# A change to a kernel

A Trainium2 kernel in raw Bass. Each change is traced through the code before it is run; then its result is given, and at the end why.

## The inputs

From the reference program:

~~~python
D_MODEL = 1024
BATCH = 1
SEQ = 512
DEPTH = 1
DEC_BATCH = 1
DEC_SEQ = 32
PAST_LEN = 1024
CHUNK = 64
D_MIX = D_MODEL
D_MLSTM = D_MIX // 2
D_RET = D_MIX - D_MLSTM
H_M = 4
H_R = 4
DH_M = D_MLSTM // H_M
DH_R = D_RET // H_R
D_FF = ((8 * D_MODEL // 3 + 255) // 256) * 256
D_IN = 4 * D_MLSTM + 4 * D_RET + 2 * H_M
ROPE_BASE = 10000.0
EPS = 1e-6
GN_EPS = 1e-5
LOG_GAMMA = np.log(1.0 - 2.0 ** (-5.0 - np.arange(H_R))).astype(np.float32)
kernel_name = "hymba_mlstm_retention_macaron_stream_step"
_drawn_inputs = setup_inputs
def setup_inputs(seed: int = 0) -> dict:
    key = jax.random.key(seed)
    ks = jax.random.split(key, 24)
    nrm = jax.random.normal
    gain = lambda k, d: 1.0 + 0.02 * nrm(k, (DEPTH, d), jnp.float32)
    b_gates = jnp.concatenate([
        0.1 * nrm(ks[10], (DEPTH, H_M), jnp.float32),
        jnp.linspace(3.0, 6.0, H_M, dtype=jnp.float32)[None, :] + 0.1 * nrm(ks[11], (DEPTH, H_M), jnp.float32)], axis=-1)
    return {
        "x_prompt": nrm(ks[0], (BATCH, SEQ, D_MODEL), jnp.float32),
        "x_sample": nrm(ks[1], (DEC_BATCH, DEC_SEQ, D_MODEL), jnp.float32),
        "state_mlstm_C": 0.1 * nrm(ks[2], (DEPTH, DEC_BATCH, H_M, DH_M, DH_M), jnp.float32),
        "state_mlstm_n": 0.1 * nrm(ks[3], (DEPTH, DEC_BATCH, H_M, DH_M), jnp.float32),
        "state_mlstm_m": 0.5 * nrm(ks[4], (DEPTH, DEC_BATCH, H_M), jnp.float32),
        "state_ret_R": 0.1 * nrm(ks[5], (DEPTH, DEC_BATCH, H_R, DH_R, DH_R), jnp.float32),
        "g_ffn1": gain(ks[6], D_MODEL),
        "w_ffn1_gate": nrm(ks[7], (DEPTH, D_MODEL, D_FF), jnp.float32) * D_MODEL ** -0.5,
        "w_ffn1_up": nrm(ks[8], (DEPTH, D_MODEL, D_FF), jnp.float32) * D_MODEL ** -0.5,
        "w_ffn1_down": nrm(ks[9], (DEPTH, D_FF, D_MODEL), jnp.float32) * D_FF ** -0.5,
        "g_mix": gain(ks[12], D_MODEL),
        "w_in": nrm(ks[13], (DEPTH, D_MODEL, D_IN), jnp.float32) * D_MODEL ** -0.5,
        "b_gates": b_gates,
        "g_gn_mlstm": gain(ks[14], D_MLSTM),
        "g_gn_ret": gain(ks[15], D_RET),
        "w_out": nrm(ks[16], (DEPTH, D_MIX, D_MODEL), jnp.float32) * D_MIX ** -0.5,
        "g_ffn2": gain(ks[17], D_MODEL),
        "w_ffn2_gate": nrm(ks[18], (DEPTH, D_MODEL, D_FF), jnp.float32) * D_MODEL ** -0.5,
        "w_ffn2_up": nrm(ks[19], (DEPTH, D_MODEL, D_FF), jnp.float32) * D_MODEL ** -0.5,
        "w_ffn2_down": nrm(ks[20], (DEPTH, D_FF, D_MODEL), jnp.float32) * D_FF ** -0.5,
        "g_final": 1.0 + 0.02 * nrm(ks[21], (D_MODEL,), jnp.float32),
    }
def setup_inputs(seed=0):
    import zlib
    import numpy as np
    out = dict(_drawn_inputs(seed))
    spreads = {}
    factors = {'g_ffn1': 3.336, 'g_gn_mlstm': 8.0, 'g_gn_ret': 7.545, 'g_ffn2': 8.0, 'g_final': 2.743}
    for name, (base, spread) in spreads.items():
        noise = np.random.default_rng([zlib.crc32(name.encode()), seed]).standard_normal(out[name].shape)
        drawn = base * np.exp(spread * noise) if base else spread * noise
        out[name] = __import__('jax').numpy.asarray(drawn.astype(out[name].dtype))
    for name, factor in factors.items():
        out[name] = (out[name] * factor).astype(out[name].dtype)
    return out
~~~

## The kernel

This version passes the check below. Parts that the changes do not touch are left out, as marked.

~~~python
from contextlib import ExitStack
import numpy as np
import concourse.bass as bass
from concourse import mybir
ALU = mybir.AluOpType
ACT = mybir.ActivationFunctionType
F32 = mybir.dt.float32
F32R = mybir.dt.float32r
P = 128
H = 4
EPS = 1e-6
GN_EPS = 1e-5
# ... lines 13 to 15 left out
def shape_tables(tp, ts):
# ... lines 17 to 32 left out
    assert table.shape == (P, 2 * t + 8 * P + 8)
    return table
def hybrid_trunk_step(nc, x_prompt, x_sample, state_mlstm_C, state_mlstm_n, state_mlstm_m, state_ret_R,
# ... lines 36 to 39 left out
    TP, D = x_prompt.shape[1], x_prompt.shape[2]
    TS = x_sample.shape[1]
    T = TP + TS
    TH = T // 2
    DT = D // P
    F = w_ffn1_gate.shape[2]
    FT = F // P
    NC = TP // P
    CH = [slice(c * P, (c + 1) * P) for c in range(NC)] + [slice(TP, T)]
    V1 = P + 1
    assert D == 8 * P and T % 2 == 0 and TH <= 512 and TP == 512 and TS == 32
    STD = 4
    PAIRS = (range(0, 8), range(8, 18))
    FC, F0 = (12, FT - 12), (0, 12)
    DOWN_K = [[(0, 6), (6, 12)], [(0, 5), (5, FT - 12)]]
    UNITS_F, TILES_F = 2 * STD + 4 * DT, 2 * STD + 2 * DT
    U_F1 = 0
    U_GATE = U_F1 + UNITS_F
    U_IN = U_GATE + 1
    U_OUT = U_IN + 8 * H
    U_F2 = U_OUT + DT
    U_END = U_F2 + UNITS_F
# ... lines 62 to 67 stand in the diff
    LAST_COLS = [slice(2 * P, T), slice(0, 2 * P)]
    END_CHUNKS = [(2, 3, NC), (0,), (1,)]
    END_COLS = [slice(2 * P, T), slice(0, P), slice(P, 2 * P)]
    STEP_OF = {c: step for step, chunks in enumerate(END_CHUNKS) for c in chunks}
    DVE_COLS, ACT_COLS = slice(0, 5 * P), slice(5 * P, D)
    RAW = 4
    T_F1 = 0
    T_GATE = T_F1 + TILES_F
    T_IN = T_GATE + 1
    T_OUT = T_IN + 8 * H
    T_F2 = T_OUT + DT
    T_STD = (T_F1, T_F2)
    T_DOWN = [[t + 2 * STD + DT * c for c in range(2)] for t in T_STD]
    def down_unit(s):
        for n in range(2):
            for c in range(2):
                if U_DOWN[n][c] <= s < U_DOWN[n][c] + 2 * DT:
                    return n, c, s - U_DOWN[n][c]
# ... lines 86 to 105 left out
    with ExitStack() as ctx:
        at = {"next": -(-nc.sbuf_base // 32) * 32}
        def sb(name, shape, dt=F32):
            handle = nc.alloc_sbuf_tensor_at(name, shape, dt, offset=at["next"])
            at["next"] += -(-int(np.prod(shape[1:])) * 4 // 32) * 32
            return handle
        def sem(name):
            return ctx.enter_context(nc.semaphore(name))
        xT = sb("xT", [P, DT, T])
# ... lines 115 to 120 left out
        sq_sum, ident = sum_ident[:, 0:T], sum_ident[:, T:T + P]
# ... lines 122 to 125 left out
        w_gates = sb("w_gates", [P, DT, 2 * H])
        row_small = sb("row_small", [H, 16])
        G_FFN1, G_MIX, G_FFN2, G_FINAL, G_GN = (DT * n for n in range(5))
        xg_region = at["next"]
        xg_hi = sb("xg_hi", [P, DT, T], F32R)
        xg_lo = sb("xg_lo", [P, DT, T], F32R)
        xg_end = at["next"]
        at["next"] = xg_region
        y_tok = sb("y_tok", [P, NC + 1, D])
        x_gain = sb("x_gain", [P, 2, T])
        rms_tok = sb("rms_tok", [P, 2, NC + 1])
        rms_bias = sb("rms_bias", [P, NC + 1])
        assert at["next"] <= xg_end
        at["next"] = stage_region = xg_end
        x_tok = sb("x_tok", [P, NC + 1, D])
        gain_rows = sb("gain_rows", [5 * DT, P])
        x_squared = sb("x_squared", [P, D])
# ... lines 143 to 148 stand in the diff
        h_lo = sb("h_lo", [P, FC[0], T], F32R)
        gate_n = sq
        h_f = sb("h_f", [P, T])
        x_op_hi = sb("x_op_hi", [P, 3, KH, TH], F32R)
        x_op_lo = sb("x_op_lo", [P, 3, KH, TH], F32R)
        w_src = sb("w_src", [P, BLOCKS - 1, KH, P])
        kept_region = at["next"]
        kept = sb("kept", [P, 2, 4, TH])
        pair_gate = sq, rstd
        pair_h = h_f, sq_sum
        ffn_end = at["next"]
        at["next"] = kept_region + 4 * TH * 4
        gate_s = sb("gate_s", [P, T])
        gate_r = sb("gate_r", [P, T])
        assert at["next"] <= ffn_end
        at["next"] = xg_region
        x_late_hi = sb("x_late_hi", [P, 4, KH, TH], F32R)
        x_late_lo = sb("x_late_lo", [P, 4, KH, TH], F32R)
        assert at["next"] <= xg_end
        at["next"] = h_region + STD * T * 4
        x_hat = sb("x_hat", [P, DT, T])
        assert at["next"] <= h_region + FC[0] * T * 4
        at["next"] = h_region + (FC[0] + STD) * T * 4
        x_sum = sb("x_sum", [P, 4, KH, TH])
        assert at["next"] <= h_region + 2 * FC[0] * T * 4
# ... lines 174 to 184 left out
        assert at["next"] <= y_ret_end
# ... lines 186 to 212 left out
        assert at["next"] <= after_y_f
# ... lines 214 to 223 left out
        assert at["next"] <= nc.sbuf_usable_end, (at["next"], nc.sbuf_usable_end, ffn_end, mixer_end)
# ... lines 225 to 231 left out
        dense = [ctx.enter_context(nc.psum_tensor(f"dense{n}", [P, 2, 512], F32)) for n in range(2)]
        X = ctx.enter_context(nc.psum_tensor("core_banks", [P, 4, 512], F32))
# ... lines 234 to 246 left out
        def last_turn(c):
            return X[0:TS, 3, 0:P] if c == NC else X[:, 3, CH[c]] if c == 1 else X[:, 2, CH[c]]
# ... lines 249 to 280 left out
        x_loaded = [sem(f"x_loaded{c}") for c in range(NC + 1)]
        x_end_loaded = sem("x_end_loaded")
        gains_loaded = sem("gains_loaded")
        quarter_loaded = [[sem(f"quarter_loaded{n}_{q}") for q in range(2)] for n in range(2)]
        quarter_hi = [sem(f"quarter_hi{n}") for n in range(2)]
        quarter_lo = [sem(f"quarter_lo{n}") for n in range(2)]
        ones_ready = sem("ones_ready")
        consts_ready = sem("consts_ready")
        gains_ready = sem("gains_ready")
        gains_moved = sem("gains_moved")
        w_loaded = [sem(f"w_loaded{n}") for n in range(RAW)]
        gates_loaded = sem("gates_loaded")
        gate_slots_zeroed = sem("gate_slots_zeroed")
        w_hi_ready = sem("w_hi_ready")
        w_lo_ready = sem("w_lo_ready")
        unit_done = sem("unit_done")
        x_moved = sem("x_moved")
        x_taken = sem("x_taken")
        x_taken_act = sem("x_taken_act")
# ... lines 300 to 305 stand in the diff
        xg_hi_ready = sem("xg_hi_ready")
        xg_lo_ready = sem("xg_lo_ready")
        norm_sums = sem("norm_sums")
        norm_root = sem("norm_root")
        rstd_ready = sem("rstd_ready")
        silu_ready = sem("silu_ready")
        silu_scaled = sem("silu_scaled")
        h_hi_ready = sem("h_hi_ready")
        h_lo_ready = sem("h_lo_ready")
        table_loaded = sem("table_loaded")
        mixer_consts = sem("mixer_consts")
        state_loaded = sem("state_loaded")
        bm_hi_ready = sem("bm_hi_ready")
        bm_split_ready = sem("bm_split_ready")
        gates_biased = sem("gates_biased")
        gates_ln = sem("gates_ln")
        gate_rows_ready = sem("gate_rows_ready")
        gate_cols_moved = sem("gate_cols_moved")
# ... lines 324 to 380 left out
        pool_step = sem("pool_step")
        def chained(eng, s):
            count = [0]
            def link(ins):
                count[0] += 1
                ins.then_inc(s, 1)
                eng.wait_ge(s, count[0])
            return link
        def w_rows(w):
            return w[0].rearrange("(k p) n -> p k n", p=P)
        block = ctx.enter_context(nc.Block())
        @block.sync
        def _(sp):
            def load_x(c):
                if c == NC - 1:
                    sp.dma_start(x_tok[:, c, 0:D // 2], x_prompt[0, CH[c], 0:D // 2]).then_inc(x_loaded[c], 16)
                    sp.dma_start(x_tok[:, c, D // 2:D], x_prompt[0, CH[c], D // 2:D]).then_inc(x_end_loaded, 16)
# ... lines 398 to 404 stand in the diff
            load_x(2)
            def load_quarter(u, q):
                k = slice(q * DT // 4, (q + 1) * DT // 4)
                sp.dma_start(w_raw[:, u, k, :], w_rows((w_ffn1_gate, w_ffn1_up)[u])[:, k, 0:P]).then_inc(quarter_loaded[u][q], 16)
            load_quarter(0, 0)
            load_x(3)
            load_quarter(1, 0)
            load_quarter(0, 1)
            load_quarter(1, 1)
            sp.dma_start(w_raw[:, 0, DT // 2:DT, :], w_rows(w_ffn1_gate)[:, DT // 2:DT, 0:P]).then_inc(w_loaded[0], 16)
            sp.dma_start(w_raw[:, 1, DT // 2:DT, :], w_rows(w_ffn1_up)[:, DT // 2:DT, 0:P]).then_inc(w_loaded[1], 16)
            sp.dma_start(row_small[:, 0:1], b_gates[0, 0:H].rearrange("(h a) -> h a", a=1)).then_inc(gates_loaded, 16)
            sp.dma_start(row_small[:, 1:2], b_gates[0, H:2 * H].rearrange("(h a) -> h a", a=1)).then_inc(gates_loaded, 16)
            sp.dma_start(row_small[:, 2:3], state_mlstm_m[0, 0].rearrange("(h a) -> h a", a=1)).then_inc(gates_loaded, 16)
            def load(i, s, step, source, nk):
                if s >= RAW:
                    sp.wait_ge(w_lo_ready, s - RAW + 1 + step * i)
                sp.dma_start(w_raw[:, s % RAW, 0:nk, :], source).then_inc(w_loaded[s % RAW], 16)
            def load_pair(n, p, w):
# ... lines 424 to 427 left out
                for o, view in blocks:
                    if p - 2 in PAIRS[p >= PAIRS[1][0]]:
                        sp.wait_ge(block_lo, BLOCKS * (P_ - 2) + o + 1)
                    elif e == 0:
                        if p == 0:
                            sp.wait_ge(unit_done, U_STD[n] + 1)
                        else:
                            sp.wait_ge(block_lo, BLOCKS * (P_ - 2) + o + 1)
                    else:
                        sp.wait_ge(w_lo_ready, units_before(n, 0 if p == 1 else 1))
                    sp.dma_start(source(e, o), view).then_inc(block_loaded[e][o], 16)
            def load_down(n, c, u, w):
# ... lines 440 to 442 left out
                if u < RAW:
                    P_ = pair_index(n, PAIRS[c][-1])
                    sp.wait_ge(block_lo, BLOCKS * P_ + (2, BLOCKS, 6, 6)[s % RAW])
                load(0, s, 0, w[:, F0[c] + a:F0[c] + b, j * P:(j + 1) * P], b - a)
            def ffn(n, w_gate, w_up, w_down):
                gate_v, up_v, down_v = w_rows(w_gate), w_rows(w_up), w_rows(w_down)
                for u in range(0 if n else 2, 2 * STD):
                    load(0, U_STD[n] + u, 0, (gate_v, up_v)[u % 2][:, :, (u // 2) * P:(u // 2 + 1) * P], DT)
                    if n == 0 and u == 3:
                        sp.dma_start(w_gates[:, :, :], w_rows(w_in)[:, :, 8 * H * P:8 * H * P + 2 * H]).then_inc(gates_loaded, 16)
# ... lines 453 to 462 left out
            for h in range(2 * H):
# ... lines 464 to 466 left out
                if h == 0:
                    sp.wait_ge(unit_done, U_GATE)
                    sp.dma_start(table[:, :], tables[:, :]).then_inc(table_loaded, 16)
                    sp.dma_start(state_in[:, 0:H, 0:P], state_mlstm_C[0, 0].rearrange("h d e -> d h e")).then_inc(state_loaded, 16)
                    sp.dma_start(state_in[:, H:2 * H, 0:P], state_ret_R[0, 0].rearrange("h d e -> d h e")).then_inc(state_loaded, 16)
                    for hh in range(H):
                        sp.dma_start(state_in[:, hh, P:V1], state_mlstm_n[0, 0, hh].rearrange("(d a) -> d a", a=1)).then_inc(state_loaded, 16)
# ... lines 474 to 476 left out
            sp.wait_ge(states_ready, 2 * H)
            stores = 0
            for state, C_out, n_out, R_out in ((state_p, C_prompt, n_prompt, R_prompt), (state_s, C_sample, n_sample, R_sample)):
                sp.dma_start(C_out[0, 0].rearrange("h d e -> d h e"), state[:, 0:H, 0:P]).then_inc(stored, 16)
                sp.dma_start(R_out[0, 0].rearrange("h d e -> d h e"), state[:, H:2 * H, 0:P]).then_inc(stored, 16)
                for hh in range(H):
                    sp.dma_start(n_out[0, 0, hh].rearrange("(d a) -> d a", a=1), state[:, hh, P:V1]).then_inc(stored, 16)
                stores += 2 + H
            for out_m, t in ((m_prompt, M_OUT), (m_sample, M_OUT + 1)):
                sp.dma_start(out_m[0, 0].rearrange("(h a) -> h a", a=1), row_small[:, t:t + 1]).then_inc(stored, 16)
                stores += 1
            sp.wait_ge(stored, 16 * stores)
            ffn(1, w_ffn2_gate, w_ffn2_up, w_ffn2_down)
            for c in (2, 3, NC, 0, 1):
                sp.wait_ge(y_done[c], 1 if c >= 2 else 2)
                if c < NC:
                    sp.dma_start(y_prompt[0, CH[c], :], y_tok[:, c, :]).then_inc(stored, 16)
                else:
                    sp.dma_start(y_sample[0, :, :], y_tok[0:TS, c, :]).then_inc(stored, 16)
            sp.wait_ge(stored, 16 * (stores + NC + 1))
        @block.tensor
        def _(pe):
# ... lines 499 to 524 left out
            def tile_free(t, i=0, step=0):
                if t < 2:
                    pe.wait_ge(x_taken, len(X_BY_DVE) - 2 * (1 - t))
# ... lines 528 to 530 left out
            def norm_sums_of(n):
                if n:
                    pe.wait_ge(sq_added, DT * n)
                else:
                    pe.wait_ge(x_rstd_ready, 1)
                    out = whole(X[:, 0:2, :])
                    for c in range(NC + 1):
                        n_c = P if c < NC else TS
                        last = nc.tensor.transpose(out[:, CH[c]], x_rstd[0:n_c, c:c + 1].broadcast_to([n_c, P]), ident[0:n_c, 0:n_c])
# ... lines 540 to 658 left out
            def turn_out(i, j):
# ... lines 660 to 663 left out
                for c in range(NC):
                    nc.tensor.transpose(X[:, b, CH[c]], x_gain[:, j % 2, CH[c]], ident[:, :])
                nc.tensor.transpose(X[0:TS, b + 1, 0:P], x_gain[:, j % 2, TP:T], ident[:, :]).then_inc(out_turned, 1)
# ... lines 667 to 688 left out
            def column_sums(out, source, chunks):
                for c in chunks:
                    n = P if c < NC else TS
                    last = nc.tensor.matmul(out[0:n, c:c + 1], source[:, CH[c]], ones[:, 0:1], start=True, stop=True)
                return last
            def turn_last(step):
# ... lines 695 to 697 left out
                for c in END_CHUNKS[step]:
                    last = nc.tensor.transpose(last_turn(c), x_gain[:, j % 2, CH[c]], ident[:, :])
# ... lines 700 to 702 left out
                    pe.wait_ge(last_summed, 1)
                else:
                    pe.wait_ge(rms_bias_ready, 1)
                    pe.wait_ge(sq_ready, DT * 3 + step)
                if step == 2:
                    pe.wait_ge(final_root, 1)
                column_sums(final_sum(step)[:, SUM_AT[step]:SUM_AT[step] + NC + 1], sq, END_CHUNKS[step]).then_inc(final_sums, 1)
            def turn_dummies(n):
                for _ in range(n):
                    nc.tensor.transpose(X[:, 1, 0:P], ident[:, :], ident[:, :])
            pe.wait_ge(ones_ready, 1)
            for _ in range(WARM_UP):
                nc.tensor.matmul(X[:, 1, 0:P], ones[:, :], ones[:, :], start=True, stop=True)
            pe.wait_ge(consts_ready, 2)
            for c, half in X_PIECES:
                if (c, half) == (2, 0):
                    pe.wait_ge(gains_loaded, 16 * 6)
# ... lines 720 to 728 stand in the diff
                    for k in range(DT // 2):
                        j = half * DT // 2 + k
# ... lines 731 to 736 stand in the diff
                return projected(h, what)[:, cols]
            def step_scores(h):
                if h >= H:
                    pe.wait_ge(rotated, 2 * (h - H) + 2)
                pe.wait_ge(evicted, T_IN + 4 * h + 3)
                if h:
                    pe.wait_ge(normed, h)
                    pe.wait_ge(normed_act, h)
                else:
                    pe.wait_ge(past_ready, 1)
                if h:
                    pe.wait_ge(y_ready, h)
                for c in range(NC):
                    nc.tensor.transpose(X[:, 0, CH[c]], p(h, 1, CH[c]), ident[:, :])
                for c in range(NC):
                    nc.tensor.transpose(X[:, 1, CH[c]], p(h, 2, CH[c]), ident[:, :])
                nc.tensor.transpose(X[:, 2, 0:P], sample_block(h, 1), ident[:, :])
                nc.tensor.transpose(X[:, 2, P:2 * P], sample_block(h, 2), ident[:, :])
                for c in range(NC):
                    nc.tensor.matmul(X[:, 3, CH[c]], p(h, 1, CH[c]), p(h, 0, CH[c]), start=True, stop=True)
                nc.tensor.matmul(X[:, 2, 2 * P:2 * P + TS], sample_block(h, 1), p(h, 0, CH[NC]),
# ... lines 758 to 780 left out
            def step_turn(h):
# ... lines 782 to 784 left out
                for c in range(NC):
                    nc.tensor.transpose(flat[:, CH[c]], o_tok[:, c, :], ident[:, :])
                nc.tensor.transpose(flat[:, TP:TP + P], o_tok[:, NC, :], ident[:, :]).then_inc(turned, 1)
# ... lines 788 to 794 left out
            def gate_columns():
                pe.wait_ge(gate_rows_ready, 1)
                for c in range(NC):
                    nc.tensor.transpose(X[:, 2, c * 64:(c + 1) * 64], row_cols[:, CH[c]], ident[0:64, 0:64])
                nc.tensor.transpose(X[0:TS, 2, NC * 64:(NC + 1) * 64], row_cols[:, TP:T], ident[0:64, 0:64])
# ... lines 800 to 857 left out
        def _(act):
            link = chained(act, act_step)
# ... lines 860 to 878 left out
            def square(j, norm):
                act.wait_ge(sq_added, DT * (norm - 1) + j)
                nc.scalar.activation(sq[:, :], xT[:, j, :], ACT.Square).then_inc(sq_ready, 1)
            def normed_hi(i, j, t, g, step):
# ... lines 883 to 885 left out
                nc.scalar.activation(xg_hi[:, j + step * i, :], xT[:, j + step * i, :], ACT.Copy,
                                     scale=gains[:, bass.ds(g + j + step * i, 1)]).then_inc(xg_hi_ready, 1)
            def root(n):
# ... lines 889 to 892 left out
                nc.scalar.activation(rstd[:, :].rearrange("p (a b) -> p a b", a=2), X[:, 0:2, 0:TH], ACT.Sqrt, scale=1.0 / D,
# ... lines 894 to 932 left out
            def copy_product(n, p, o):
                e, P_ = p % 2, pair_index(n, p)
                act.wait_ge(product_done, BLOCKS * P_ + o + 1)
                nc.scalar.activation(kept[:, e, KEPT.index(o), :], pair_banks(e)[BANK[o]], ACT.Copy).then_inc(product_copied, 1)
# ... lines 937 to 1005 left out
            def down(n, c):
                for j in range(DT):
# ... lines 1008 to 1023 left out
                    else:
# ... lines 1025 to 1028 left out
                        nc.scalar.activation(x_gain[:, j % 2, :], xT[:, j, :], ACT.Copy,
                                             scale=gains[:, G_FINAL + j:G_FINAL + j + 1]).then_inc(x_gained, 1)
            def last_times_gain(step):
# ... lines 1032 to 1034 left out
                nc.scalar.activation(x_gain[:, (DT - 1) % 2, cols], xT[:, DT - 1, cols], ACT.Copy,
                                     scale=gains[:, G_FINAL + DT - 1:G_FINAL + DT]).then_inc(x_gained, 1)
            def last_root(step):
                act.wait_ge(final_sums, step + 1)
                if step:
# ... lines 1040 to 1042 left out
                    last = nc.scalar.activation(rms_tok[:, 0, c:c + 1], final_sum(step)[:, a:a + 1], ACT.Sqrt, scale=1.0 / D,
                                                bias=rms_bias[:, c:c + 1])
                else:
                    nc.scalar.activation(rms_tok[:, 0, 2:4], final_sum(0)[:, 2:4], ACT.Sqrt, scale=1.0 / D, bias=eps[:, :])
                    last = nc.scalar.activation(rms_tok[0:TS, 0, NC:NC + 1], final_sum(0)[0:TS, NC:NC + 1], ACT.Sqrt, scale=1.0 / D,
# ... lines 1048 to 1054 left out
            def last_part():
                last_times_gain(0)
                last_root(0)
                scale_chunk(3, slice(0, D))
                act.wait_ge(early_sums, 1)
                nc.scalar.activation(rms_bias[:, 0:2], final_sum(1)[:, EARLY_SUM:EARLY_SUM + 2], ACT.Identity, scale=1.0 / D, bias=eps[:, :])\
                    .then_inc(rms_bias_ready, 1)
                last_times_gain(1)
                last_root(1)
                last_times_gain(2)
                last_root(2)
                scale_chunk(0, ACT_COLS)
                scale_chunk(1, ACT_COLS)
            for n, g in enumerate((g_ffn1, g_mix, g_ffn2)):
                nc.scalar.dma_start(gain_rows[n * DT:(n + 1) * DT, :], g[0].rearrange("(k p) -> k p", p=P)).then_inc(gains_loaded, 16)
            nc.scalar.dma_start(gain_rows[G_FINAL:G_FINAL + DT, :], g_final.rearrange("(k p) -> k p", p=P)).then_inc(gains_loaded, 16)
            nc.scalar.dma_start(gain_rows[G_GN:G_GN + H, :], g_gn_mlstm[0].rearrange("(k p) -> k p", p=P)).then_inc(gains_loaded, 16)
            nc.scalar.dma_start(gain_rows[G_GN + H:G_GN + 2 * H, :], g_gn_ret[0].rearrange("(k p) -> k p", p=P)).then_inc(gains_loaded, 16)
            act.wait_ge(consts_ready, 2)
            link(nc.scalar.activation(unused[:, :], eps[:, :], ACT.Square))
            def square_x(n, c):
                act.wait_ge(x_loaded[c], 16)
                if c == NC - 1:
# ... lines 1078 to 1085 stand in the diff
            act.wait_ge(gains_moved, 1)
            nc.scalar.activation(gains[:, :], X[:, 3, 0:5 * DT], ACT.Copy).then_inc(gains_ready, 1)
            act.wait_ge(x_moved, X_PIECES.index(X_BY_ACT) + 1)
            c, half = X_BY_ACT
            a = half * DT // 2
            nc.scalar.activation(xT[:, a:a + DT // 2, CH[c]], dense[c % 2][:, half, :].rearrange("p (k d) -> p k d", d=P), ACT.Copy)\
                .then_inc(x_taken_act, 1)
            def quarter_to_hi(u, q):
                k = slice(q * DT // 4, (q + 1) * DT // 4)
                act.wait_ge(quarter_loaded[u][q], 16)
                nc.scalar.activation(w_hi[:, u, k, :], w_raw[:, u, k, :], ACT.Copy).then_inc(quarter_hi[u], 1)
            quarter_to_hi(0, 0)
            for j in range(DT):
                act.wait_ge(x_taken, len(X_BY_DVE) - (j < DT // 2))
                if j == DT // 2:
                    act.wait_ge(x_taken_act, 1)
                normed_hi(0, j, None, G_FFN1, 0)
                if j == 0:
# ... lines 1104 to 1111 left out
            for n, c in enumerate(X_ORDER[-2:]):
                square_x(len(X_ORDER) - 2 + n, c)
# ... lines 1114 to 1145 left out
            def step_weights(h):
# ... lines 1147 to 1149 left out
                for c in range(NC + 1):
                    n = P if c < NC else TS
                    last = nc.scalar.activation(weights[0:n, CH[c]], weights_arg[0:n, CH[c]], ACT.Exp,
# ... lines 1153 to 1157 left out
                for c in range(NC + 1):
                    if h:
                        source = row_all[:, h % 2, CH[c]]
                    else:
                        source = X[:, 2, CH[c]] if c < NC else X[:, 3, 0:TS]
                    last = nc.scalar.activation(past[:, CH[c]], source, ACT.Exp, bias=m_prev_all[:, h, c:c + 1])
# ... lines 1164 to 1167 left out
            link(nc.scalar.activation(unused[:, :], eps[:, :], ACT.Exp))
            act.wait_ge(gates_biased, 1)
            link(nc.scalar.activation(rows[:, E_ROW, :], rows[:, F_ROW, :], ACT.Abs))
            link(nc.scalar.activation(rows[:, LF_ROW, :], rows[:, E_ROW, :], ACT.Exp, scale=-1.0))
            nc.scalar.activation(rows[:, E_ROW, :], rows[:, LF_ROW, :], ACT.Ln, bias=ones[0:H, 0:1]).then_inc(gates_ln, 1)
            link(nc.scalar.activation(unused[:, :], eps[:, :], ACT.Exp))
# ... lines 1174 to 1215 left out
        def _(dve):
            link = chained(dve, dve_step)
# ... lines 1218 to 1230 left out
            def normed_lo(i, j, norm, g, step):
                dve.wait_ge(xg_hi_ready, DT * norm + j + 1 + step * i)
                nc.vector.scalar_tensor_tensor(
                    xg_lo[:, j + step * i, :], xT[:, j + step * i, :], gains[:, bass.ds(g + j + step * i, 1)],
# ... lines 1235 to 1261 left out
            def sum_t2(n, p):
# ... lines 1263 to 1267 left out
                nc.vector.tensor_tensor(source(e, 2), source(e, 1), source(e, 5), ALU.add).then_inc(pair_summed, 1)
            def sum_t4(n, p):
# ... lines 1270 to 1272 left out
                nc.vector.tensor_tensor(source(e, 6), source(e, 2), source(e, 3), ALU.add).then_inc(pair_summed, 1)
# ... lines 1274 to 1293 left out
            def make_x_hat(n, norm, j):
                g = (G_FFN1, None, G_FFN2)[norm] + j
                nc.vector.scalar_tensor_tensor(x_hat[:, j, :], xT[:, j, :], gains[:, g:g + 1], rstd[:, :], ALU.mult, ALU.mult)\
                    .then_inc(x_made, 1)
            def make_x_sum(n, k):
                x11, x12, x21, x22 = (x_source(0), x_source(3), x_hat[:, 0:KH, TH:T], x_source(6))
                a, b, op = ((x21, x22, ALU.subtract), (x11, x_source(1), ALU.add), (x11, x21, ALU.add),
# ... lines 1301 to 1303 left out
            def gate_first(n, p, Q):
# ... lines 1305 to 1309 left out
                nc.vector.tensor_tensor(pair_gate[0][:, 0:TH], pair_banks(0)[2], kept[:, 0, 0, :], ALU.add).then_inc(pair_gate_made, 1)
            def gate_second(n, p):
                dve.wait_ge(product_copied, 4 * pair_index(n, p) + 4)
                nc.vector.tensor_tensor(pair_gate[1][:, TH:T], kept[:, 0, 3, :], kept[:, 0, 1, :], ALU.add).then_inc(pair_gate_made, 1)
# ... lines 1314 to 1317 left out
            def up_first(n, p):
# ... lines 1319 to 1325 left out
                nc.vector.tensor_tensor(pair_h[0][:, 0:TH], pair_banks(1)[2], kept[:, 1, 0, :], ALU.add).then_inc(pair_up_taken, 1)
# ... lines 1327 to 1330 left out
            def up_second(n, p):
                dve.wait_ge(product_copied, 4 * pair_index(n, p) + 4)
                nc.vector.tensor_tensor(pair_h[1][:, TH:T], kept[:, 1, 3, :], kept[:, 1, 1, :], ALU.add)
# ... lines 1334 to 1456 left out
            def down(n, c, norm):
                for j in range(DT):
# ... lines 1459 to 1471 left out
                    if n and c and j == DT - 1:
# ... lines 1473 to 1475 left out
                        scale_last(2, slice(0, D))
                        scale_last(NC, slice(0, D))
# ... lines 1478 to 1490 left out
                    nc.vector.tensor_tensor(sq[:, :], xT[:, j, :], xT[:, j, :], ALU.mult).then_inc(sq_ready, 1)
                    if n == 0 and j == DT - 1:
                        dve.wait_ge(sq_ready, DT)
                        nc.vector.tensor_tensor(sq_sum[:, :], sq_sum[:, :], sq[:, :], ALU.add).then_inc(sq_added, 1)
# ... lines 1495 to 1498 left out
            def add_residual(s, unit_step, i, j, tile, factor, step):
                dve.wait_ge(unit_done, s + 1 + unit_step * i)
                x = split_cols(xT[:, j + step * i, :])
                nc.vector.scalar_tensor_tensor(x, halves(tile), factor, x, ALU.mult, ALU.add).then_inc(evicted, 1)
            def last_residual(step, tile):
# ... lines 1504 to 1506 left out
                nc.vector.scalar_tensor_tensor(xT[:, j, cols], tile[:, part, a:a + cols.stop - cols.start], 0.5, xT[:, j, cols],
                                               ALU.mult, ALU.add).then_inc(last_part_taken, 1)
                dve.wait_ge(last_part_taken, step + 1)
                dve.wait_ge(sq_added, DT * 3 - 1)
                nc.vector.tensor_tensor(sq[:, cols], xT[:, j, cols], xT[:, j, cols], ALU.mult).then_inc(sq_ready, 1)
                if step == 0:
                    dve.wait_ge(sq_ready, DT * 3)
                    nc.vector.tensor_tensor(sq[:, cols], sq[:, cols], sq_sum[:, cols], ALU.add).then_inc(last_summed, 1)
# ... lines 1515 to 1524 left out
                if NC in chunks:
                    last = nc.vector.tensor_copy(y_tok[0:TS, NC, j * P:(j + 1) * P], last_turn(NC))
                last.then_inc(out_taken, 1)
                dve.wait_ge(final_root, step + 1)
                last = nc.vector.reciprocal(rms_tok[:, 1, a:b], rms_tok[:, 0, a:b])
                if NC in chunks:
                    last = nc.vector.reciprocal(rms_tok[0:TS, 1, NC:NC + 1], rms_tok[0:TS, 0, NC:NC + 1])
                last.then_inc(final_rstd, 1)
            def scale_last(c, cols):
                n = P if c < NC else TS
                dve.wait_ge(final_rstd, STEP_OF[c] + 1)
                dve.wait_ge(out_taken, DT + STEP_OF[c])
                nc.vector.tensor_scalar(y_tok[0:n, c, cols], y_tok[0:n, c, cols], rms_tok[0:n, 1, c:c + 1], None, ALU.mult)\
                    .then_inc(y_done[c], 1)
            for c, half in X_BY_DVE:
                dve.wait_ge(x_moved, X_PIECES.index((c, half)) + 1)
                if c < NC:
                    tiles = dense[c % 2][:, half, :].rearrange("p (k d) -> p k d", d=P)
# ... lines 1543 to 1550 stand in the diff
                nc.vector.tensor_tensor(w_lo[:, u, k, :], w_raw[:, u, k, :], w_hi[:, u, k, :].bitcast(F32), ALU.subtract)\
                    .then_inc(quarter_lo[u], 1)
            quarter_to_lo(0, 0)
            for j in range(DT):
                normed_lo(0, j, 0, G_FFN1, 0)
                if j == 0:
                    quarter_to_lo(1, 0)
                if j == 1:
                    quarter_to_lo(0, 1)
                    quarter_to_lo(1, 1)
                if j == 3:
                    for u in range(2):
# ... lines 1563 to 1570 stand in the diff
                    return nc.vector.tensor_tensor(split_cols(out), halves(bank_of(t)), split_cols(rstd[:, :]), ALU.mult)
                return nc.vector.scalar_tensor_tensor(split_cols(out), halves(bank_of(t)), scale, split_cols(rstd[:, :]),
                                                      ALU.mult, ALU.mult)
            def take_rotated(t, n):
                if n:
                    dve.wait_ge(rotated, n)
                else:
                    dve.wait_ge(tables_scaled, 1)
                tile = halves(bank_of(t))
                nc.vector.tensor_tensor(split_cols(rot[:, 0, :]), tile, split_cols(table[:, COS:COS + T]), ALU.mult)
                for a, b in ((0, 64), (64, 0)):
                    last = nc.vector.tensor_tensor(split_cols(rot[a:a + 64, 1, :]), tile[b:b + 64],
                                                   split_cols(table[b:b + 64, SIN:SIN + T]), ALU.mult)
                last.then_inc(evicted, 1)
            def gate_rows_start():
                dve.wait_ge(unit_done, U_GATE + 1)
                tile = halves(bank_of(T_GATE))
                nc.vector.tensor_tensor(split_cols(rows[:, I_ROW, :]), tile[0:H], split_cols(rstd[0:H, :]), ALU.mult)
# ... lines 1589 to 1594 left out
                nc.vector.scalar_tensor_tensor(rows[:, I_ROW, :], rows[:, I_ROW, :], row_small[:, 0:1], rows[:, E_ROW, :],
                                               ALU.add, ALU.add)
                nc.vector.scalar_tensor_tensor(rows[:, F_ROW, :], rows[:, F_ROW, :], row_small[:, 1:2], rows[:, LF_ROW, :],
                                               ALU.add, ALU.add).then_inc(gates_biased, 1)
                nc.vector.tensor_scalar(row_small[:, M_PREV:M_PREV + 1], row_small[:, 2:3], 0.0, None, ALU.mult)
                nc.vector.tensor_copy(row_small[:, M_PREV + NC:M_PREV + NC + 1], row_small[:, 2:3])
            def gate_rows_end():
                dve.wait_ge(gates_ln, 1)
                r = lambda n, cols=slice(0, T): rows[:, n, cols]
                link(nc.vector.scalar_tensor_tensor(r(LF_ROW), r(F_ROW), 0.0, r(E_ROW), ALU.min, ALU.subtract))
                nc.vector.tensor_tensor_scan(r(M_ROW, slice(0, TP)), r(LF_ROW, slice(0, TP)), r(I_ROW, slice(0, TP)), 0.0,
                                             ALU.add, ALU.max)
                nc.vector.tensor_tensor_scan(r(M_ROW, CH[NC]), r(LF_ROW, CH[NC]), r(I_ROW, CH[NC]), row_small[:, 2:3],
                                             ALU.add, ALU.max)
                for c in range(NC + 1):
                    n = P if c < NC else TS
                    last = nc.vector.tensor_tensor_scan(r(B_ROW, CH[c]), ones[0:H, 0:n], r(LF_ROW, CH[c]), 0.0, ALU.mult, ALU.add)
                link(last)
# ... lines 1613 to 1640 left out
            def step_states(h):
# ... lines 1642 to 1644 left out
                add = lambda c: X[:, 0 if c < 3 else 1, (c % 3) * V1:(c % 3 + 1) * V1]
                def kept(c, n):
                    if h < H:
                        return past[:, CH[c].stop - 1:CH[c].stop]
                    return float(np.exp(LOG_GAMMA[h - H] * np.float32(n)))
                sample_in = state_in[:, h, :]
                nc.vector.scalar_tensor_tensor(state_s[:, h, :], sample_in, kept(NC, TS), X[:, 1, V1:2 * V1], ALU.mult, ALU.add)
                link(nc.vector.tensor_copy(chain[:, 0, :], add(0)))
                for c in range(1, NC):
                    out = chain[:, c, :] if c < NC - 1 else state_p[:, h, :]
                    last = nc.vector.scalar_tensor_tensor(out, chain[:, c - 1, :], kept(c, P), add(c), ALU.mult, ALU.add)
                    if c < NC - 1:
                        link(last)
                last.then_inc(states_ready, 1)
            def step_norm(h):
# ... lines 1660 to 1670 left out
                link(last)
# ... lines 1672 to 1677 left out
                link(last)
                if h < H:
                    link(nc.vector.reciprocal(inv, den))
                    link(nc.vector.tensor_tensor(var, mean_var[:, :, 1], inv, ALU.mult))
                    link(nc.vector.tensor_tensor(var, var, inv, ALU.mult))
                    nc.vector.tensor_scalar(var, var, GN_EPS, None, ALU.add).then_inc(var_ready, 1)
                    dve.wait_ge(root_ready, h + 1)
                    link(nc.vector.tensor_tensor(scale, root, inv, ALU.mult))
                else:
                    nc.vector.tensor_scalar(var, mean_var[:, :, 1], GN_EPS, None, ALU.add).then_inc(var_ready, 1)
                    dve.wait_ge(root_ready, h + 1)
                    link(nc.vector.tensor_copy(scale, root))
                nc.vector.scalar_tensor_tensor(shift, mean_var[:, :, 0], -1.0, scale, ALU.mult, ALU.mult).then_inc(shift_ready, 1)
                dve.wait_ge(shift_ready, h + 1)
                for c in range(ACT_CHUNKS[0]):
                    last = nc.vector.tensor_scalar(o_tok[:, c, :], mixed(c), scale[:, c:c + 1], shift[:, c:c + 1],
                                                   ALU.mult, ALU.add)
# ... lines 1695 to 1703 left out
            def step_arg(h):
# ... lines 1705 to 1712 left out
                nc.vector.tensor_tensor(grid(weights_arg[:, 0:TP]), grid(row), m, ALU.add)
                nc.vector.tensor_tensor(weights_arg[0:TS, TP:T], row_end, mask[0:TS, 0:TS], ALU.add).then_inc(arg_ready, 1)
# ... lines 1715 to 1751 left out
            dve.wait_ge(y_hi_ready, 2 * H)
            nc.vector.tensor_tensor(y_lo(2 * H - 1), y_f[:, :], y_hi(2 * H - 1).bitcast(F32), ALU.subtract).then_inc(y_lo_ready, 1)
            split_lo(0, U_OUT + 3, 0)
            for j in range(3):
                add_residual(U_OUT + j, 0, 0, j, out_tile(j), 1.0, 0)
            for j in range(DT):
                if j > 1:
                    split_lo(0, U_OUT + j + 2, 0)
                if j > 2:
                    add_residual(U_OUT + j, 0, 0, j, out_tile(j), 1.0, 0)
                normed_lo(0, j, 2, G_FFN2, 0)
            ffn(1, 2)
        @block.gpsimd
        def _(pool):
            link = chained(pool, pool_step)
            def triangle(ap, pattern, op, fill, base=0, mult=1):
                return nc.gpsimd.affine_select(out=ap, in_=ap, compare_op=op, fill=fill, base=base, pattern=pattern,
# ... lines 1769 to 1777 stand in the diff
                    link(nc.gpsimd.memset(sq_sum[:, :], 0.0))
                pool.wait_ge(sq_ready, DT * (norm - 1) + j + 1 + step * i)
                if not reset:
                    pool.wait_ge(sq_added, DT * (norm - 1) + j + step * i)
                nc.gpsimd.tensor_tensor(sq_sum[:, :], sq_sum[:, :], sq[:, :], ALU.add).then_inc(sq_added, 1)
            def add_blocks(n, p, w):
                e, P_ = p % 2, pair_index(n, p)
                a = pair_tile(p) * P
                quarter = lambda k, m: w_rows(w)[:, KH * k:KH * (k + 1), a + m * P:a + (m + 1) * P]
                pool.wait_ge(block_loaded[e][1], 16 * (P_ // 2 + 1))
                nc.gpsimd.dma_start(source(e, 1), quarter(0, 0), accum_op=ALU.add).then_inc(block_summed[e][1], 16)
                pool.wait_ge(block_loaded[e][4], 16 * (P_ // 2 + 1))
                nc.gpsimd.dma_start(source(e, 4), quarter(1, 1), accum_op=ALU.add).then_inc(block_summed[e][4], 16)
            def ffn(n, norm, w_gate, w_up):
                for p in range(NP):
                    add_blocks(n, p, (w_gate, w_up)[p % 2])
                pool.wait_ge(pair_h_lo, NP * (n + 1))
                for j in range(DT - 1):
                    add_square(0, j, norm + 1, 0, reset=j == 0)
                    if n == 0 and j == DT - 2:
                        pool.wait_ge(unit_done, U_GATE - 3)
# ... lines 1799 to 1805 stand in the diff
            link(nc.gpsimd.memset(mask[:, :], 0.0))
            link(triangle(mask[:, :], [[1, P]], ALU.is_ge, -1e30, mult=-1))
            link(nc.gpsimd.memset(sel[:, :, :], 1.0))
            link(triangle(sel[:, :, :], [[-1, H], [0, P]], ALU.is_equal, 0.0))
            nc.gpsimd.memset(row_cols[:, :], 0.0)
            nc.gpsimd.memset(scores[:, TP:T], 0.0)
            nc.gpsimd.memset(k_tail[:, NC, :], 0.0)
            nc.gpsimd.memset(v_tok[:, NC, 0:P], 0.0)
            nc.gpsimd.memset(o_tok[:, NC, :], 0.0)
            nc.gpsimd.memset(neg_m_exp[:, :, :], 1.0)
            nc.gpsimd.memset(v_tok[:, :, P:V1], 1.0)
            nc.gpsimd.memset(small[:, 0, :], 1.0)
            nc.gpsimd.memset(mean_var[:, :, :], 0.0)
            nc.gpsimd.memset(small[:, 6, :], -0.5)
            nc.gpsimd.memset(state_in[:, H:2 * H, P:V1], 0.0).then_inc(mixer_consts, 1)
            def step_q_past(h):
                if h < H:
                    pool.wait_ge(past_ready, h + 1)
# ... lines 1824 to 1853 left out
            for h in range(2 * H):
                for u in range(4):
                    if h == 1 and u == 3:
                        spread_row(3)
                    if h >= H and u < 2:
                        pool.wait_ge(evicted, T_IN + 4 * h + u + 1)
                        nc.gpsimd.tensor_tensor(projected(h, u), rot[:, 0, :], rot[:, 1, :], ALU.add).then_inc(rotated, 1)
# ... lines 1861 to 1876 left out
_INS = ['x_prompt', 'x_sample', 'state_mlstm_C', 'state_mlstm_n', 'state_mlstm_m', 'state_ret_R', 'g_ffn1',
        'w_ffn1_gate', 'w_ffn1_up', 'w_ffn1_down', 'g_mix', 'w_in', 'b_gates', 'g_gn_mlstm', 'g_gn_ret', 'w_out',
        'g_ffn2', 'w_ffn2_gate', 'w_ffn2_up', 'w_ffn2_down', 'g_final']
def kernel(**inputs):
# ... lines 1881 to 1884 left out
    xp, xs = inputs['x_prompt'].shape, inputs['x_sample'].shape
# ... lines 1886 to 1899 left out
~~~

## The check

Each version is built for the chip and then run in the instruction-level simulator with its race detector on. The run must end, and the outputs must be finite and agree with the reference within bounds. A version can fail by a data race, a semaphore race, a deadlock, NaN or inf, wrong values, a read of memory that it has not written, or a refusal by the build. The simulator fills memory that was never written with NaN and refuses most reads of bytes that still belong to an earlier tile.

## Change 1, to the kernel above

~~~diff
--- before.py
+++ after.py
@@ -62,6 +62,10 @@
     U_STD = (U_F1, U_F2)
     U_DOWN = [[u + 2 * STD + 2 * DT * c for c in range(2)] for u in U_STD]
     X_ORDER = (0, 1, NC, 2, 3)
+    SAMPLE_PARTS = P // TS
+    SAMPLE_COLS = D // SAMPLE_PARTS
+    SAMPLE_TURNS = SAMPLE_COLS // P
+    assert TS * SAMPLE_PARTS == P and SAMPLE_TURNS * P * SAMPLE_PARTS == D
     X_PIECES = [(c, half) for c in X_ORDER for half in ((0, 1) if c < NC else (0,))]
     X_BY_ACT = (2, 1)
     X_BY_DVE = [piece for piece in X_PIECES if piece != X_BY_ACT]
@@ -143,6 +147,7 @@
         x_sums = sb("x_sums", [P, NC + 1])
         x_rstd = sb("x_rstd", [P, NC + 1])
         minus_half = sb("minus_half", [P, NC + 1])
+        sample_pick = sb("sample_pick", [P, TS])
         at["next"] = stage_region
         h_region = at["next"]
         h_hi = sb("h_hi", [P, FC[0], T], F32R)
@@ -300,6 +305,8 @@
         x_summed = sem("x_summed")
         x_mean_ready = sem("x_mean_ready")
         x_rstd_ready = sem("x_rstd_ready")
+        sample_summed = sem("sample_summed")
+        picks_ready = sem("picks_ready")
         evicted = sem("evicted")
         sq_ready = sem("sq_ready")
         sq_added = sem("sq_added")
@@ -398,7 +405,8 @@
                 elif c < NC:
                     sp.dma_start(x_tok[:, c, :], x_prompt[0, CH[c], :]).then_inc(x_loaded[c], 16)
                 else:
-                    sp.dma_start(x_tok[0:TS, c, :], x_sample[0, :, :]).then_inc(x_loaded[c], 16)
+                    sp.dma_start(x_tok[:, c, 0:SAMPLE_COLS], x_sample[0].rearrange("t (q d) -> (t q) d", q=SAMPLE_PARTS))\
+                        .then_inc(x_loaded[c], 16)
             load_x(0)
             load_x(1)
             load_x(NC)
@@ -720,9 +728,8 @@
                     nc.tensor.transpose(X[:, 3, 0:5 * DT], gain_rows[:, :], ident[0:5 * DT, 0:5 * DT]).then_inc(gains_moved, 1)
                 pe.wait_ge(x_end_loaded if (c, half) == (NC - 1, 1) else x_loaded[c], 16)
                 if c == NC:
-                    for j in range(DT):
-                        last = nc.tensor.transpose(X[:, 2, j * TS:(j + 1) * TS], x_tok[0:TS, c, j * P:(j + 1) * P],
-                                                   ident[0:TS, 0:TS])
+                    for j in range(SAMPLE_TURNS):
+                        last = nc.tensor.transpose(X[:, 2, j * P:(j + 1) * P], x_tok[:, c, j * P:(j + 1) * P], ident[:, :])
                 else:
                     if c >= 2:
                         pe.wait_ge(x_taken, X_BY_DVE.index((c - 2, half)) + 1)
@@ -731,6 +738,10 @@
                         last = nc.tensor.transpose(dense[c % 2][:, half, k * P:(k + 1) * P], x_tok[:, c, j * P:(j + 1) * P],
                                                    ident[:, :])
                 last.then_inc(x_moved, 1)
+            pe.wait_ge(picks_ready, 1)
+            pe.wait_ge(x_summed, X_ORDER.index(NC) + 1)
+            nc.tensor.matmul(X[0:TS, 3, 5 * DT:5 * DT + 1], sample_pick[:, :], x_sums[:, NC:NC + 1], start=True, stop=True)\
+                .then_inc(sample_summed, 1)
             turn_dummies(KEEP_WARM)
             ffn(0, 0)
             def p(h, what, cols):
@@ -1078,8 +1089,8 @@
                     act.wait_ge(x_end_loaded, 16)
                 if n:
                     act.wait_ge(x_summed, n)
-                r = P if c < NC else TS
-                nc.scalar.activation(x_squared[0:r, :], x_tok[0:r, c, :], ACT.Square, accum_out=x_sums[0:r, c:c + 1])\
+                n_cols = D if c < NC else SAMPLE_COLS
+                nc.scalar.activation(x_squared[:, 0:n_cols], x_tok[:, c, 0:n_cols], ACT.Square, accum_out=x_sums[:, c:c + 1])\
                     .then_inc(x_summed, 1)
             for n, c in enumerate(X_ORDER[:-2]):
                 square_x(n, c)
@@ -1543,8 +1554,9 @@
                     a = half * DT // 2
                     nc.vector.tensor_copy(xT[:, a:a + DT // 2, CH[c]], tiles).then_inc(x_taken, 1)
                 else:
-                    tiles = X[:, 2, 0:DT * TS].rearrange("p (k d) -> p k d", d=TS)
-                    nc.vector.tensor_copy(xT[:, :, CH[c]], tiles).then_inc(x_taken, 1)
+                    tiles = X[:, 2, 0:SAMPLE_COLS].rearrange("p (j t q) -> p j q t", t=TS, q=SAMPLE_PARTS)
+                    nc.vector.tensor_copy(xT[:, :, CH[c]].rearrange("p (q j) t -> p j q t", j=SAMPLE_TURNS), tiles)\
+                        .then_inc(x_taken, 1)
             def quarter_to_lo(u, q):
                 k = slice(q * DT // 4, (q + 1) * DT // 4)
                 dve.wait_ge(quarter_hi[u], q + 1)
@@ -1563,8 +1575,11 @@
                         dve.wait_ge(w_hi_ready, u + 1)
                         nc.vector.tensor_tensor(w_lo[:, u, DT // 2:DT, :], w_raw[:, u, DT // 2:DT, :],
                                                 w_hi[:, u, DT // 2:DT, :].bitcast(F32), ALU.subtract).then_inc(w_lo_ready, 1)
+            dve.wait_ge(sample_summed, 1)
+            nc.vector.tensor_scalar(x_rstd[0:TS, NC:NC + 1], X[0:TS, 3, 5 * DT:5 * DT + 1], 1.0 / D, EPS, ALU.mult, ALU.add)\
+                .then_inc(x_mean_ready, 1)
             dve.wait_ge(x_summed, NC + 1)
-            nc.vector.tensor_scalar(x_rstd[:, :], x_sums[:, :], 1.0 / D, EPS, ALU.mult, ALU.add).then_inc(x_mean_ready, 1)
+            nc.vector.tensor_scalar(x_rstd[:, 0:NC], x_sums[:, 0:NC], 1.0 / D, EPS, ALU.mult, ALU.add).then_inc(x_mean_ready, 1)
             ffn(0, 0)
             def take(t, out, scale=None):
                 if scale is None:
@@ -1769,9 +1784,12 @@
                                                channel_multiplier=mult)
             nc.gpsimd.memset(ones[:, :], 1.0).then_inc(ones_ready, 1)
             link(nc.gpsimd.memset(ident[:, :], 0.0))
-            link(nc.gpsimd.memset(x_sums[:, :], 0.0))
+            link(nc.gpsimd.memset(x_rstd[:, :], 1.0))
             triangle(ident[:, :], [[-1, P]], ALU.not_equal, 1.0).then_inc(consts_ready, 1)
             nc.gpsimd.memset(eps[:, :], EPS).then_inc(consts_ready, 1)
+            link(nc.gpsimd.memset(sample_pick[:, :], 1.0))
+            link(triangle(sample_pick[:, :], [[-SAMPLE_PARTS, TS]], ALU.is_ge, 0.0))
+            triangle(sample_pick[:, :], [[SAMPLE_PARTS, TS]], ALU.is_ge, 0.0, base=SAMPLE_PARTS - 1, mult=-1).then_inc(picks_ready, 1)
             def add_square(i, j, norm, step, reset=False):
                 if reset:
                     pool.wait_ge(norm_sums, norm)
@@ -1799,7 +1817,7 @@
                         nc.gpsimd.memset(w_hi[:, U_GATE % 4, :, :].bitcast(F32), 0.0).then_inc(gate_slots_zeroed, 1)
             link(nc.gpsimd.memset(sq_sum[:, :], 0.0))
             link(nc.gpsimd.memset(minus_half[:, :], -0.5))
-            pool.wait_ge(x_mean_ready, 1)
+            pool.wait_ge(x_mean_ready, 2)
             nc.gpsimd.tensor_tensor(x_rstd[:, :], x_rstd[:, :], minus_half[:, :], ALU.pow).then_inc(x_rstd_ready, 1)
             ffn(0, 0, w_ffn1_gate, w_ffn1_up)
             pool.wait_ge(unit_done, U_GATE)
~~~

### Trace

1. The diff, in order.
- Constants: `SAMPLE_PARTS` = 128/32 = 4, `SAMPLE_COLS` = 1024/4 = 256, `SAMPLE_TURNS` = 2.
- SBUF: adds `sample_pick` [128, 32] after `minus_half` in the stage region.
- Semaphores: adds `sample_summed` and `picks_ready`.
- SP: the sample load fills `x_tok[:, 4, 0:256]` on 128 partitions.
- PE: two full transposes into `X[:, 2, 0:256]` replace eight small ones. A new matmul writes `X[0:32, 3, 40:41]`.
- ACT: `square_x` uses all partitions, with 256 columns for the sample.
- DVE: the copy to `xT` is permuted, and the mean is split into two writes of `x_rstd` with two `x_mean_ready` increments.
- Pool: the memset of `x_sums` is gone. `x_rstd` is set to 1.0, `sample_pick` is built, and the wait on `x_mean_ready` becomes 2.

2. Does the load address the right data? `"t (q d) -> (t q) d"` with q=4 puts x_sample[t, 256q + d] at partition 4t+q, column d. The source strides are 1024 for t and 256 for q, so the merged dimension has one step of 256. Partition 0 holds t=0, features 0..255; partition 5 holds t=1, features 256..511; partition 127 holds t=31, features 768..1023. The destination partitions come from dim 0. Correct.

3. Transposes: turn j writes `X[d, 2, 128j + 4t + q]` = x[t, 256q + 128j + d], which is feature tile k = 2q + j. DVE reads `"p (j t q) -> p j q t"`, giving steps 128, 1 and 4 with counts 2, 4 and 32. The destination `"p (q j) t -> p j q t"` with j=2 splits the eight tiles as k = 2q + j. For j=1, q=3, t=31 the source column is 128+124+3 = 255 and the destination is tile 7, token 31. Both operands have three free dimensions and equal counts. Their dtype is fp32, and PSUM is read, not written. The copy closes.

4. The `x_moved` and `x_taken` counts still advance by one for the sample piece, since `last.then_inc(x_moved, 1)` follows either branch. `X_PIECES` keeps nine entries and `X_BY_DVE` eight. No later threshold moves.

5. Square sums: for the sample, ACT writes `x_squared[:, 0:256]` and `accum_out=x_sums[:, 4:5]` on 128 partitions. Each other chunk writes its whole column too, so nothing of `x_sums` is unwritten once `x_summed` is 5. Was the removed zero needed as a seed? The accumulator sums the activation's own results in the engine. The old zero covered partitions 32..127 of column 4, which are now written. This closes with little doubt.

6. `sample_pick`: the first select keeps p - 4t >= 0 and the second keeps 3 - p + 4t >= 0. Column t therefore holds ones at partitions 4t..4t+3. The memset and first select are linked, and the second increments `picks_ready`, for which PE waits. The matmul forms `sample_pick.T @ x_sums[:, 4]`, [32, 1]: the sum over one token's four parts. K=128, M=32 and N=1 in fp32 are legal, and the values are right.

7. Space: the stage region holds 20480 (`x_tok`) + 512 (`gain_rows`) + 4096 (`x_squared`) + 3 x 32 + 128 = 25312 bytes. `h_hi`, over the same bytes, takes 12 x 544 x 4 = 26112, so the new tensor stays inside it. PE reads `sample_pick` before issuing `ffn(0, 0)`; h values need PE products of that ffn, so overlay writes come later.

8. `x_rstd`: Pool's linked memset of 1.0 precedes `picks_ready`. PE waits for that before `sample_summed`, and DVE waits for `sample_summed` before its first write. DVE writes [0:32, 4] and [:, 0:4], which are disjoint. Pool waits for `x_mean_ready` 2, both from one in-order engine. Partitions 32..127 of column 4 hold 1.0, and 1.0 to the power -0.5 is finite. The matmul result is read by DVE only after `sample_summed`. Closed.

9. Can it deadlock? PE waits for `x_summed` 3. ACT makes it in `square_x` for chunks 0, 1 and NC, which needs loads and `consts_ready` only. PE's earlier pieces wait for DVE copies, which do not wait for `sample_summed`; DVE reaches that wait after the `normed_lo` loop. ACT's last two squares do not depend on PE's ffn by their printed waits. No cycle appears.

10. Bank 3 of `X` is now used twice. PE writes the gains turn into `X[:, 3, 0:40]` and increments `gains_moved`. ACT reads it with `nc.scalar.activation(gains[:, :], X[:, 3, 0:5 * DT], ACT.Copy).then_inc(gains_ready, 1)`, on partitions 0..127. The new matmul writes `X[0:TS, 3, 5 * DT:5 * DT + 1]`, partitions 0..31, in the same 2 KiB bank. Is that write ordered after ACT's read?

11. The waits before the matmul are these. `x_summed` 3 comes from ACT's third square, issued before the gains copy, so it does not cover the copy. `picks_ready` comes from Pool, which has waited only on its own chain. The pieces of chunks 2 and 3 wait for `x_taken` of chunks 0 and 1, DVE increments reached through `x_moved` only. `x_loaded` and `x_end_loaded` come from DMAs. The piece taken by ACT, (2, 1), is never awaited in this loop, and neither is `gains_ready`. No path leads from the completion of ACT's copy to the matmul.

12. The bytes are disjoint: columns 0..39 against column 40. The Trainium skill's PSUM page says that a TensorE write and a ScalarE read in one bank and 32-partition quadrant collide even at disjoint columns, and that the guard must be by bank and quadrant. Quadrant 0 is shared. On the likely schedule the copy ends well before chunk 3 has arrived, so an overlap in time is possible rather than certain, but no semaphore excludes it.

13. Does the kernel elsewhere order by bank? `column_sums` at step 2 waits for `final_root` 1 before writing other columns of a sum tile, which suggests so. The lines defining `final_sum` are left out, so this is only a hint.

14. DVE's read of `X[0:32, 3, 40]` against ACT's copy: `normed_lo` waits for `xg_hi_ready`, whose instructions follow the gains copy on ACT, so it closes. Against later PE writes: `turn_dummies` uses bank 1 and `norm_sums_of(0)` uses banks 0 and 1 after `x_rstd_ready`. The bank map of ffn tiles is left out.

15. Weighing: layout, values, counts, initialisation and space all close. One fault remains, the PE write to bank 3, quadrant 0, with nothing to order it after ACT's gains read. It would be met as a PSUM bank conflict if unordered accesses are judged by bank; disjoint columns and a favourable schedule leave a real chance of a pass. The forecast is a data race at that matmul.

Verdict before the run: it fails with a data race (chance of passing: 45 in 100).

### Result

The version failed with a data race.

~~~text
PsumBankConflict: PSUM bank conflict (core 0): PE WRITE(core_banks) and the earlier Activation READ(core_banks) both use PSUM bank 7, partitions 0-31, and nothing orders them: the earlier instruction is Activation instruction #11 and engine PE is only synchronized with Activation instructions through #10.
Prior Instruction I-9925 : ACT Activation wait:S[gains_moved]>=1 out=[dt.float32@gains_57_set:[[40, 128], [1, 40]]] in=[dt.float32@core_banks_set+1536:[[2048, 128], [1, 40]], 0, 1, 0] func=ActivationFunctionType.Copy  update:S[gains_ready]++1
Current Instruction I-847 :  PE Matmult wait:S[x_summed]>=3 out=[dt.float32@core_banks_set+1576:[[2048, 32], [1, 1]]] in=[dt.float32@x_sums_71_set+4:[[5, 128], [1, 1]], dt.float32@sample_pick_74_set:[[32, 128], [1, 32]]] start_tensor_calc=True stop_tensor_calc=True tile_size=(128, 32) tile_position=(0, 0)  update:S[sample_summed]++1
~~~

## Trying a fix

Steps 11 and 12 found this: I-847 writes `core_banks` element 1576, bank 7, partitions 0-31, while I-9925, Activation #11, may still read elements 1536 to 1575 there. PE is ordered only through #10. A wait for `gains_ready` 1 supplies the missing order.

~~~diff
--- before.py
+++ after.py
@@ -739,4 +739,5 @@
                                                    ident[:, :])
                 last.then_inc(x_moved, 1)
+            pe.wait_ge(gains_ready, 1)
             pe.wait_ge(picks_ready, 1)
             pe.wait_ge(x_summed, X_ORDER.index(NC) + 1)
~~~

`gains_ready` rises on completion of the gains copy, so the matmul follows its read. The copy waits for `gains_moved`, which PE increments earlier, and for ACT's first squares; no cycle appears. No printed count or space total changes. The remaining risk is a later write to bank 7 by an ffn tile whose bank map is left out, not ordered after DVE's read of the sum. A pass is the likelier outcome. Chance of passing: 83 in 100.

The patched version passed the check.

The run confirms that the wait on `gains_ready` clears the conflict and adds no deadlock; the patched version was not run on a chip. It cures the fault with just the missing order. What it gives up is any overlap of the gains copy with the matmul and the PE work queued behind it. The try left open the order of later ffn writes to bank 7; the pass found no fault there, though the bank map stays unprinted.

## Why change 1 failed

The deciding rule is that two engines conflict by PSUM bank and 32-partition quadrant, not by byte, and that, with no barrier between them, only a wait reaching the reader's completion orders them. The Trainium skill's PSUM page gives the bank and quadrant part. Before the change no matmul stood at this place, so no guard was lost; the new access needed one.

A run on a chip could go wrong too: by that page, accesses that overlap in time raise `PSUM_COLLISION` and mostly give the reader wrong data. Whether they overlap there was not tested.

The trace in hindsight. The forecast was right. Step 11 decided it by going through the waits before the matmul, and step 12 applied the bank and quadrant rule to disjoint columns. The list in step 11 is not complete: it leaves out `ones_ready`, `consts_ready` and `gains_loaded`. PE waits for all three before it issues the gains turn, so none of them can cover the copy, and the conclusion stands. Step 7 names only the h values as the overlay, but `x_hat` lies over `sample_pick` too; DVE waits for `sample_summed` before it makes any of `x_hat`, so that order also holds. The recount agrees: 25312 bytes against 26112, and nine pieces with eight taken by DVE. The result settles the doubt in step 15: the checker judges by bank and by order, so a favourable schedule does not help. Step 12's "the copy ends well before chunk 3 has arrived" is a timing guess, not run. Step 13 rested on the left-out `final_sum` and decided nothing; step 14 left the ffn bank map open. The patched version shows that the layout, counts and pick matrix of steps 2 to 9 pass in the simulator.

To carry over. When a change puts a new access into spare columns of a PSUM bank, list every other engine's access to that bank and 32-partition quadrant, and find for each the wait, direct or through a chain, that puts the later of the two after the completion of the earlier, since disjoint columns give no protection.
